# A change to a kernel

A Trainium2 kernel in raw Bass. Each change is traced through the code before it is run; then its result is given, and at the end why.

## The inputs

From the reference program:

~~~python
D_MODEL = 2048
BATCH = 1
SEQ = 256
DEPTH = 4
N_MIXERS = 4
N_SSD = (DEPTH + 3) // 4
N_FOX = (DEPTH + 2) // 4
N_MLA = (DEPTH + 1) // 4
N_S5 = DEPTH // 4
ALPHA = (2.0 * DEPTH) ** 0.25
BETA = (8.0 * DEPTH) ** -0.25
LN_EPS = 1e-5
RMS_EPS = 1e-6
Q_BLOCK = 128
SSD_EXPAND = 2
SSD_D_INNER = SSD_EXPAND * D_MODEL
SSD_HEADDIM = 64
SSD_HEADS = SSD_D_INNER // SSD_HEADDIM
SSD_GROUPS = 8
SSD_STATE = 128
SSD_CONV = 4
SSD_CHUNK = 128
SSD_CONV_DIM = SSD_D_INNER + 2 * SSD_GROUPS * SSD_STATE
SSD_IN_DIM = SSD_D_INNER + SSD_CONV_DIM + SSD_HEADS
DT_PROJ_SCALE = 0.1
FOX_HEADS = 16
FOX_HEAD_DIM = D_MODEL // FOX_HEADS
FOX_WIDTH = FOX_HEADS * FOX_HEAD_DIM
FOX_IN_DIM = 4 * FOX_WIDTH + FOX_HEADS
FGATE_PROJ_SCALE = 0.1
MLA_HEADS = 16
MLA_Q_RANK = 512
MLA_KV_RANK = 512
MLA_NOPE = 128
MLA_ROPE = 64
MLA_V = 128
MLA_WIDTH = MLA_HEADS * MLA_V
MLA_IN_DIM = MLA_Q_RANK + MLA_KV_RANK + MLA_ROPE + MLA_WIDTH
ROPE_BASE = 10000.0
S5_WIDTH = D_MODEL
S5_GROUP = 16
def setup_inputs(seed=0):
    out = dict(first_inputs(seed))
    for name, value in second_inputs(seed + 1).items():
        if name != "x":
            out[name + "_2"] = value
    return out
def setup_inputs(seed=0):
    import zlib
    import numpy as np
    out = dict(_drawn_inputs(seed))
    spreads = {}
    factors = {'ssd_conv_b': 5.59,
     'ssd_norm_w': 8.0,
     'mla_q_norm': 8.0,
     'mla_kv_norm': 8.0,
     's5_lambda_re': 64.0,
     's5_lambda_im': 64.0,
     's5_log_step': 64.0,
     's5_b_re': 64.0,
     's5_b_im': 64.0,
     's5_c_re': 64.0,
     's5_c_im': 64.0,
     's5_d': 6.666,
     's5_w_glu': 2.892,
     's5_b_glu': 8.0,
     'g_mix_2': 3.149,
     'diff_lambda_2': 4.531,
     'diff_subln_2': 5.566,
     'g_cross_2': 8.0,
     'g_mem_2': 8.0,
     'g_ffn_2': 4.094,
     'conv_b_2': 28.654,
     'g_final_2': 7.703}
    for name, (base, spread) in spreads.items():
        noise = np.random.default_rng([zlib.crc32(name.encode()), seed]).standard_normal(out[name].shape)
        drawn = base * np.exp(spread * noise) if base else spread * noise
        out[name] = jnp.asarray(drawn.astype(out[name].dtype))
    for name, factor in factors.items():
        out[name] = (out[name] * factor).astype(out[name].dtype)
    return out
~~~

## The kernel

This version passes the check below. Parts that the changes do not touch are left out, as marked.

~~~python
from contextlib import ExitStack
import numpy as np
import concourse.bass as bass
from concourse import mybir
F32 = mybir.dt.float32
F32R = mybir.dt.float32r
I32 = mybir.dt.int32
ACT = mybir.ActivationFunctionType
ALU = mybir.AluOpType
AX = mybir.AxisListType
P = 128
T = 256
TT = T // P
D = 2048
# ... lines 15 to 22 stand in the diff
NEG = -1e30
TWO_PI = 2 * np.pi
SSD_GROUPS, SSD_HEADS, SSD_INNER = 8, 64, 4096
E8 = SSD_HEADS // SSD_GROUPS
# ... lines 27 to 29 left out
FOX_SLOT = SSD_GROUPS * 16 + 1
MLA_SLOT = FOX_SLOT + 4 * 20 + 1
S5_SLOT = MLA_SLOT + 9 + 4 * 12
CKV_SLOT = S5_SLOT + 64
MIX_SLOT = CKV_SLOT + 8
CROSS_SLOT = MIX_SLOT + 8 * 12
FFN_SLOT = CROSS_SLOT + 8
SLOTS = FFN_SLOT + 11 * 12
def weight_stream(w):
    stream = np.zeros((SLOTS, P, SLOT), np.float32)
    at = [0]
# ... lines 41 to 111 left out
    for lo, hi in ((0, 3), (3, 4)):
# ... lines 113 to 123 left out
    for h in range(MIX_HEADS):
        q, step = mix_columns(h)
# ... lines 126 to 224 left out
class At:
    def __init__(self, first, step=0, it=None):
        self.first, self.step, self.it = first, step, it
    def plus(self, k):
        return At(self.first + k, self.step, self.it)
    def half(self):
        assert self.step % 2 == 0
        return At(self.first // 2, self.step // 2, self.it)
    def times(self, k):
        return At(self.first * k, self.step * k, self.it)
    def value(self):
        return self.first if self.it is None else self.it * self.step + self.first
def wait(engine, sem, at, k=0):
    at = at.plus(k) if isinstance(at, At) else At(at + k)
    if at.it is not None:
        assert at.step + at.first > 0
        engine.wait_ge(sem, at.value())
    elif at.first > 0:
        engine.wait_ge(sem, at.first)
class Claims:
    def __init__(self):
# ... lines 246 to 253 stand in the diff
        if self.it is None:
            self.used[pair] += 1
            return At(self.used[pair] - 1)
        self.local[pair] += 1
        return At(self.used[pair] - self.start * self.step[pair] + self.local[pair] - 1, self.step[pair], self.it)
def build(nc, a):
    with ExitStack() as keep:
        program(nc, a, keep)
def program(nc, a, keep):
    def sb(name, shape, dt=F32, within=keep):
        return within.enter_context(nc.sbuf_tensor(name, shape, dt))
    def sem(name):
        return keep.enter_context(nc.semaphore(name))
# ... lines 267 to 275 stand in the diff
    with ExitStack() as s:
        x5 = sb("x5", [P, 2, 4, 64], within=s)
# ... lines 278 to 290 left out
    small = sb("small", [P, KC, 64])
# ... lines 292 to 297 left out
    with ExitStack() as s:
        src = sb("src", [P, TT, D], within=s)
    with ExitStack() as s:
# ... lines 301 to 320 left out
        cw = sb("cw", [P, 5, 48], within=s)
        cwg = sb("cwg", [P, 5, 6], within=s)
        hrow = sb("hrow", [P, 64], within=s)
        hcol = sb("hcol", [64, 2], within=s)
        nw = sb("nw", [P, 32], within=s)
# ... lines 326 to 387 left out
    memory = (offs, rows2)
# ... lines 389 to 409 left out
    with ExitStack() as s:
# ... lines 411 to 420 left out
    COPIES = 32
    acs_dram = nc.dram_tensor("acs_scratch", [SSD_HEADS, T], F32, kind="Internal").ap()
# ... lines 423 to 429 stand in the diff
    free = [sem("pair0_free"), sem("pair1_free")]
    params_loaded = sem("params_loaded")
# ... lines 432 to 568 left out
    def slot_width(n):
        i = n.first + n.step * (n.it is not None)
        if i < 4 or i < FOX_SLOT - 16 and (i - 1) % 16 >= 12:
            return SLOT // 2
        r = n.first + n.step - MIX_SLOT
        if not 0 <= r < CROSS_SLOT - MIX_SLOT:
            return SLOT
        return 4 * 384 if r < 8 or (r - 8) % 12 < 8 else 2 * N
    EARLY = {x + LEAD for x in (FOX_SLOT, MLA_SLOT, S5_SLOT, MIX_SLOT, CROSS_SLOT, FFN_SLOT)}
# ... lines 578 to 593 stand in the diff
        for n in range(slot, slot + (1 if slot == S5_SLOT else 2)):
            low_in_halves(pool, n)
    def low_in_halves(pool, n):
        pool.wait_ge(hi_ready, n + 1)
        pool.wait_ge(lo_ready, n)
# ... lines 599 to 613 stand in the diff
                out = pairs[pair][tt][:, lo:hi]
                at = slice(tt * P, tt * P + P)
                start, stop = first and k == 0, last and k == chunks - 1
                nc.tensor.matmul(out, xh[:, k0 + k, at], wh[:, k, lo:hi], start=start, stop=False)
                nc.tensor.matmul(out, xh[:, k0 + k, at], wl[:, k, lo:hi], start=False, stop=False)
                ins = nc.tensor.matmul(out, xl[:, k0 + k, at], wh[:, k, lo:hi], start=False, stop=stop)
        if done:
            ins.then_inc(slots_used, 1)
# ... lines 622 to 630 stand in the diff
                at = slice(c * P, c * P + P)
                start, stop = s == 0 and k == 0 and c % 2 == 0, s == 3 and k == 3 and c % 2 == 1
                nc.tensor.matmul(out, wh[:, k, at], XH[:, 4 * s + k, :], start=start, stop=False)
                nc.tensor.matmul(out, wl[:, k, at], XH[:, 4 * s + k, :], start=False, stop=False)
                ins = nc.tensor.matmul(out, wh[:, k, at], XL[:, 4 * s + k, :], start=False, stop=stop)
        if ks[-1] == 3:
            ins.then_inc(slots_used, 1)
    def out_products_of(pe, claims, n, c, pair, chunks=4, first=0):
        wait(pe, free[pair], claims.claim(pair))
        products(pe, n.plus(c), chunks, N, pair, True, True, YH, YL, k0=first)
    def begin_half(pe, claims, slot, chunks, begun, c, upto):
        if begun[c] == 0 and c % 2 == 0:
            wait(pe, free[c // 2], claims.claim(c // 2))
        half_products(pe, At(slot + c), chunks, bank[c][:, :], 0, range(begun[c], upto))
        begun[c] = upto
    def last_products(pe, claims, slot, i, source, chunks=4, begun=(0, 0, 0, 0), turn_second=None, beside=None):
        for tt in range(TT):
            for c in range(4):
                if beside is not None:
                    beside(tt, c)
                if turn_second is not None and (tt, c) == (0, 2):
                    turn_second()
                if turn_second is not None and (tt, c) == (1, 0):
                    pe.wait_ge(yl_ready, SSD_GROUPS + 1)
                if c % 2 == 0 and (tt or not begun[c]):
                    wait(pe, free[c // 2], claims.claim(c // 2))
                rest = range(0 if tt else begun[c], chunks)
                half_products(pe, At(slot + c), chunks, bank[c][:, :], tt, rest).then_inc(slots_used if tt else half_done, 1)
                if tt == 1 and c == 2 and i is not None:
                    turn_groups(pe, i, source, 0, 2)
        if i is not None:
# ... lines 662 to 670 stand in the diff
            nc.tensor.matmul(out, YH[:, k, at], wl[:, k, :], start=False, stop=False)
            ins = nc.tensor.matmul(out, YL[:, k, at], wh[:, k, :], start=False, stop=k == chunks - 1)
        return ins
    def first_products(pe, claims, n, width, pair, i, source, ends=True):
        wait(pe, free[pair], claims.claim(pair))
        for s in range(2):
            pe.wait_ge(xl_ready, 8 * i + s + 1)
            products(pe, n.plus(s), 4, width, pair, s == 0, False, k0=4 * s, tts=(0,), done=False)
        turn_groups(pe, i, source, 4, 6)
        for s in range(2):
            pe.wait_ge(xl_ready, 8 * i + 4 + s + 1)
            products(pe, n.plus(s), 4, width, pair, s == 0, False, k0=4 * s, tts=(1,))
            turn_groups(pe, i, source, 6 + s, 7 + s)
        pe.wait_ge(xl_ready, 8 * i + 7)
        products(pe, n.plus(2), 4, width, pair, False, False, k0=8)
        pe.wait_ge(xl_ready, 8 * i + 8)
        if ends:
            products(pe, n.plus(3), 4, width, pair, False, True, k0=12)
    def add_half(dve, slot, tt, c):
# ... lines 690 to 692 left out
        else:
            dve.wait_ge(slots_used, slot + c + 1)
        at = acc[:, tt, c * N:c * N + N]
        ins = nc.vector.tensor_tensor(at, at, bank[c][:, :], ALU.add)
# ... lines 697 to 701 left out
    def add_out(dve, n, c, pair):
        wait(dve, slots_used, n, c + 1)
# ... lines 704 to 707 left out
    def evacuate(act, dst, pair, n, width=N):
        wait(act, slots_used, n, 1)
        for tt in range(TT):
            ins = nc.scalar.activation(dst[:, tt, 0:width], pairs[pair][tt][:, 0:width], ACT.Copy)
# ... lines 712 to 714 left out
    def ask(kind):
        asked[kind] += 1
# ... lines 717 to 725 stand in the diff
            ins = nc.tensor.matmul(out, wh[:, k, :], XL[:, k, :], start=False, stop=k == KC - 1)
        ins.then_inc(slots_used, 1)
# ... lines 728 to 730 left out
    def turn_groups(pe, i, source, lo, hi):
        for q in range(lo, hi):
# ... lines 733 to 739 left out
            for k in range(4):
                ins = nc.tensor.transpose(bank[4 + q % 4][:, k * P:k * P + P],
                                          rows_of(source, tt, slice((c + k) * P, (c + k + 1) * P)), ident)
            ins.then_inc(xt_done, 1)
    def turn_high(act, i, lo=0, hi=8):
        for q in range(lo, hi):
            tt, c = q // 4, 4 * (q % 4)
            if i == 5:
                act.wait_ge(slots_used, CKV_SLOT + 2 * (q % 4) + 2)
            act.wait_ge(xt_done, 8 * i + q + 1)
            nc.scalar.activation(XH[:, c:c + 4, tt * P:tt * P + P],
                                 bank[4 + q % 4][:, :].rearrange("p (k t) -> p k t", k=4), ACT.Copy).then_inc(xh_ready, 1)
    def turn_low(dve, i, lo=0, hi=8):
# ... lines 753 to 768 left out
    def last_out(dve, slot, i, norm, begun=False, low_second=None, beside=None):
# ... lines 770 to 784 left out
        if i is not None:
            turn_low(dve, i, 2, 6)
            dve.wait_ge(lo_ready, slot + 3 + LEAD)
# ... lines 788 to 841 left out
    def power(pool, count, lo=0, hi=TT):
# ... lines 843 to 853 left out
    loads = 0
# ... lines 855 to 863 left out
    def ssd_tensor(pe, claims):
# ... lines 865 to 884 left out
        def diagonal(g, c):
            wait(pe, m_ready, g.times(4), 2 * c + 2)
# ... lines 887 to 893 left out
        def group(g, n, first, last):
# ... lines 895 to 903 left out
            wait(pe, nat_ready, g.times(2), 1)
            wait(pe, y_read, g.times(3))
# ... lines 906 to 909 left out
            for k in range(6):
                for tt in range(TT):
                    source = natx[:, tt, k * P:k * P + P] if k < 4 else natbc[:, tt, (k - 4) * P:(k - 3) * P]
# ... lines 913 to 944 left out
            wait(pe, y_read, g.times(3), 1)
# ... lines 946 to 948 left out
                for s in range(4):
                    products(pe, n.plus(12 + s), 4, 256, 0, s == 0, s == 3, k0=4 * s)
# ... lines 951 to 960 stand in the diff
    def ssd_scalar(act):
        def time_steps_one():
# ... lines 963 to 972 left out
        def high_out(g):
            wait(act, yt_done, g, 1)
            for k in range(4):
                ins = nc.scalar.activation(YH[:, k, :], bank[6 + k // 2][:, (k % 2) * T:(k % 2) * T + T], ACT.Copy,
                                           scale=nwg(g, k))
            ins.then_inc(yh_ready, 1)
        def high_half(g, tt):
            wait(act, yt_done, g, 1 + tt)
            for k in range(4):
                lo = (k % 2) * T + tt * P
                ins = nc.scalar.activation(YH[:, k, tt * P:tt * P + P], bank[6 + k // 2][:, lo:lo + P], ACT.Copy,
# ... lines 984 to 989 left out
        def exps(g, k):
            wait(act, seg_ready, g.times(4), k + 1)
            nc.scalar.activation(decay[:, k % 2, :, :], decay[:, k % 2, :, :], ACT.Exp).then_inc(decay_ready, 1)
        def group(g, n, first, last):
# ... lines 994 to 1005 left out
            wait(act, ydiag_done, g.times(2))
# ... lines 1007 to 1011 left out
            nc.scalar.activation(bnat[:, :], bank[6][:, 0:P], ACT.Copy).then_inc(bnat_ready, 1)
# ... lines 1013 to 1027 left out
            nc.scalar.activation(state[:, :], bank[5][:, :], ACT.Copy, scale=0.25).then_inc(state_ready, 1)
# ... lines 1029 to 1052 left out
        split_high(act, At(3 + LEAD))
        time_steps_one()
# ... lines 1055 to 1062 stand in the diff
        last_splits(act, FOX_SLOT - 4, 1, True)
    def nwg(g, k):
        if g.it is None:
            return nw[:, 4 * g.first + k:4 * g.first + k + 1]
        return nw[:, bass.ds(g.it * 4 + (4 * g.first + k), 1)]
    def ssd_vector(dve):
        dve.wait_ge(params_loaded, 16 * 5)
        nc.vector.tensor_scalar(hrow[:, :], hrow[:, :], 0.5, None, ALU.mult)
        def time_steps(n):
            wait(dve, slots_used, n, 1)
# ... lines 1073 to 1100 left out
            ins.then_inc(dt_ready, 1)
            dve.drain()
        def heads(x, g, lo=0, n=E8):
            if g.it is None:
                return x[:, g.first * E8 + lo:g.first * E8 + lo + n]
            return x[:, bass.ds(g.it * E8 + (g.first * E8 + lo), n)]
        def wide(x):
            return x.unsqueeze(2).to_broadcast([P, E8, 64])
        def by_head(x):
            return x.rearrange("p (e c) -> p e c", c=64)
        def low_out(g):
# ... lines 1112 to 1137 left out
        def finish_last(g, n, o):
            wait(dve, nat_ready, g.times(2), 2)
# ... lines 1140 to 1147 left out
            wait(dve, ydiag_done, g.times(2), 2)
# ... lines 1149 to 1157 left out
        def seg(g, k):
            c, half = k // 2, k % 2
            dve.drain()
            if k == 0:
                wait(dve, arow_loaded, g.times(16), 16)
            for e in range(4):
                h = 4 * half + e
# ... lines 1165 to 1167 left out
        def weighted(g, k):
            c, half = k // 2, k % 2
            wait(dve, decay_ready, g.times(4), k + 1)
            nc.vector.tensor_tensor(em[:, c, 4 * half:4 * half + 4, :], decay[:, k % 2, :, :],
                                    cbm[:, c:c + 1, :].to_broadcast([P, 4, P]), ALU.mult).then_inc(m_ready, 1)
        def group(g, n, first, last):
            if not first:
                low_out(g.plus(-1))
            if g.it is None:
                xs = slice(4 * g.first, 4 * g.first + 4)
# ... lines 1178 to 1186 stand in the diff
                    nc.vector.tensor_copy(acsg[:, c, :], heads(acs[:, c, :], g))
            for s in range(2):
# ... lines 1189 to 1199 left out
            for j in range(4):
                for k in range(6):
                    b = bank[4 + k // 2][:, (k % 2) * T:(k % 2) * T + T]
                    if j == 0:
                        ins = nc.vector.tensor_scalar(xc[:, k, :], b, cwg[:, 3, k:k + 1], cwg[:, 4, k:k + 1],
                                                      ALU.mult, ALU.add)
                    else:
                        ins = nc.vector.scalar_tensor_tensor(xc[:, k, j:T], b[:, 0:T - j], cwg[:, 3 - j, k:k + 1],
# ... lines 1208 to 1258 left out
            wait(dve, ydiag_done, g.times(2), 1)
# ... lines 1260 to 1269 left out
            wait(dve, nat_ready, g.times(2), 2)
# ... lines 1271 to 1273 left out
            wait(dve, ydiag_done, g.times(2), 2)
# ... lines 1275 to 1294 left out
                    split_low(dve, n.plus(s + LEAD))
        for s in range(1, 3):
# ... lines 1297 to 1304 stand in the diff
        last_out(dve, FOX_SLOT - 4, 1, layer_norm(1), True, lambda: low_half(At(SSD_GROUPS - 1), 1))
    def load_decay_rows(pool, g):
        if g.it is None:
            rows = acs_dram[g.first * E8:g.first * E8 + E8, :]
        else:
            wait(pool, seg_ready, g.times(4))
            rows = acs_dram[bass.ds(g.times(E8).value(), E8), :]
        pool.dma_start(arow[:, :, :].rearrange("p h t -> p (h t)"),
                       rows.rearrange("h t -> (h t)").partition_broadcast(P)).then_inc(arow_loaded, 16)
    def ssd_pool(pool):
# ... lines 1315 to 1319 left out
        with pool.Fori(1, SSD_GROUPS) as it:
            load_decay_rows(pool, At(0, 1, it))
            power(pool, At(0, 1, it))
        for tt in range(TT):
            power(pool, At(SSD_GROUPS + tt), tt, tt + 1)
        served_pool[0] += SSD_GROUPS + 1
# ... lines 1326 to 1339 left out
        for j, at in enumerate((0, K_AT[kind])):
# ... lines 1341 to 1382 left out
    def head_to_sbuf(act, m, p, pair, n, kind):
        wait(act, slots_used, n, 1)
# ... lines 1385 to 1446 left out
        for q, lo, keys in ((0, 0, P), (1, P, T)):
            nc.vector.tensor_scalar(prob2[:, lo:lo + keys], prob2[:, lo:lo + keys], rsum[:, 1, q:q + 1], None, ALU.mult)
        dve.drain()
        for q, lo, keys in ((0, 0, P), (1, P, T)):
# ... lines 1451 to 1488 left out
    def head_low(dve, m, place, kind):
        wait(dve, headh_ready, m, 1)
        nc.vector.scalar_tensor_tensor(YL[:, place, :], bank[7][:, T:2 * T],
                                       subg[:, 0:1] if kind == "diff" else HEAD_SCALE[kind],
                                       YH[:, place, :].bitcast(F32), ALU.mult, ALU.subtract).then_inc(headl_ready, 1)
    def fox_tensor(pe, claims):
# ... lines 1495 to 1504 left out
        def body(m, n, first):
            o = 0
            for h in range(4):
# ... lines 1508 to 1531 left out
                if h == 1 and not first:
                    o = 4
                    wait(pe, headl_ready, m)
# ... lines 1535 to 1544 stand in the diff
        def begin(c, upto):
            begin_half(pe, claims, slot, chunks, begun, c, upto)
        turn_head(pe, At(m - 1))
        turn_qk(pe, At(m), m % 2, kind)
        if chunks == 4:
# ... lines 1550 to 1553 left out
        begin(0, chunks - 1)
        begin(1, chunks - 1)
        turn_probs(pe, At(m), kind)
        begin(2, chunks - 1)
        values(pe, At(m), m % 2, kind)
        begin(3, chunks - 1)
        turn_head(pe, At(m))
        pe.wait_ge(headl_ready, m + 1)
        last_products(pe, claims, slot, i, source, chunks, begun)
    def last_heads_scalar(act, m, kind, slot, i, places=4):
        place = m % places
# ... lines 1565 to 1569 left out
    def last_heads_vector(dve, m, kind, slot, i, norm, places=4):
        place = m % places
# ... lines 1572 to 1581 left out
    def fox_scalar(act):
# ... lines 1583 to 1588 left out
        def body(m, n, first):
            o = 0
            for h in range(4):
                p = h % 2
                before, two = not (first and h == 0), not (first and h < 2)
                for s in range(4):
                    split_high(act, n.plus(4 * h + s + o + LEAD))
                    if s == 0 and two:
                        head_high(act, m.plus(h - 2), (h - 2) % 4, "fox")
                    if s == 1 and before:
                        exponentials(act, m.plus(h - 1), "fox")
                head_to_sbuf(act, m.plus(h), p, p, n.plus(4 * h + 3 + o), "fox")
                if h == 0 and first:
                    split_high(act, n.plus(4 + LEAD))
                    forget_gates()
                    o = 1
                if h == 1 and not first:
                    o = 4
# ... lines 1607 to 1614 stand in the diff
            dve.wait_ge(params_loaded, 16 * 6)
            wait(dve, slots_used, n, 1)
# ... lines 1617 to 1642 left out
        def body(m, n, first):
            o = 0
            for h in range(4):
                p = h % 2
                before, two = not (first and h == 0), not (first and h < 2)
                for s in range(4):
                    split_low(dve, n.plus(4 * h + s + o + LEAD))
                    if s == 0 and two:
                        head_low(dve, m.plus(h - 2), (h - 2) % 4, "fox")
                    if s == 0 and before:
                        qk_to_sbuf(dve, m.plus(h - 1), "fox")
                    if s == 1 and before:
                        logits(dve, m.plus(h - 1), "fox")
                    if s == 2 and before:
                        probs_to_sbuf(dve, m.plus(h - 1), "fox")
                    if s == 3 and before:
                        head_output(dve, m.plus(h - 1), 1 - p, "fox", None)
                    if s == 0 and first and h == 1:
                        gate_columns()
                    if s == 0 and first and h == 3:
                        dve.wait_ge(cumk_loaded, 16)
                if h == 0 and first:
                    split_low(dve, n.plus(4 + LEAD))
                    forget_gates(n.plus(4))
                    o = 1
                if h == 1 and not first:
                    o = 4
                    for c in range(4):
# ... lines 1671 to 1678 stand in the diff
    PI_SAFE = 3.1415925
    def mla_tensor(pe, claims):
# ... lines 1681 to 1733 left out
        def body(m, n):
# ... lines 1735 to 1788 left out
    def mla_scalar(act):
# ... lines 1790 to 1809 left out
        for j in range(2):
            for tt in range(TT):
                act.wait_ge(lat_done, 2 * j + tt + 1)
                nc.scalar.activation(LH[:, 4 * j:4 * j + 4, tt * P:tt * P + P],
                                     bank[4 + 2 * j + tt][:, :].rearrange("p (k t) -> p k t", k=4),
                                     ACT.Copy).then_inc(lath_ready, 1)
# ... lines 1816 to 1833 left out
        def body(m, n):
            o = n.plus(10)
            split_high(act, n.plus(LEAD))
            head_high(act, m.plus(-3), 1, "mla")
            exponentials(act, m.plus(-2), "mla")
            split_high(act, n.plus(1 + LEAD))
            split_high(act, n.plus(2 + LEAD))
            head_to_sbuf(act, m, 0, 0, n, "mla")
            head_high(act, m.plus(-2), 2, "mla")
            exponentials(act, m.plus(-1), "mla")
            split_high(act, n.plus(3 + LEAD))
            split_high(act, n.plus(4 + LEAD))
            head_high(act, m.plus(-1), 3, "mla")
            head_to_sbuf(act, m.plus(1), 1, 0, n.plus(4), "mla")
            split_high(act, n.plus(5 + LEAD))
            wait(act, head_ready, m)
            evacuate(act, z4, 1, n.plus(5))
            exponentials(act, m, "mla")
            nc.scalar.activation(tz4, z4, ACT.Tanh, scale=0.5).then_inc(nat_ready, 1)
            for s in range(6, 10):
                split_high(act, n.plus(s + LEAD))
            exponentials(act, m.plus(1), "mla")
            split_high(act, o.plus(LEAD))
            head_to_sbuf(act, m.plus(2), 0, 0, o, "mla")
            head_high(act, m, 0, "mla")
            split_high(act, o.plus(1 + LEAD))
            head_to_sbuf(act, m.plus(3), 1, 1, o.plus(1), "mla")
# ... lines 1861 to 1880 left out
    def mla_vector(dve):
# ... lines 1882 to 1905 left out
        dve.wait_ge(slots_used, MLA_SLOT + 9)
# ... lines 1907 to 1964 left out
        def body(m, n, b):
# ... lines 1966 to 2128 left out
    def s5_scalar(act):
# ... lines 2130 to 2139 left out
        def ring(c):
            nc.scalar.activation(ring5[:, :, 1:64], co5[:, R4, 4 * c:4 * c + 4].unsqueeze(2).to_broadcast([P, 4, 63]),
                                 ACT.Copy).then_inc(ring_ready, 1)
# ... lines 2143 to 2173 left out
        def highs(q):
            nc.scalar.activation(XH[:, 4 * q:4 * q + 4, :], uy5[:, 4 * q:4 * q + 4, :], ACT.Copy).then_inc(y5h_ready, 1)
        def keep_z(b):
            act.wait_ge(slots_used, n + 16 + 4 * b + 4)
            pair = b % 2
            nc.scalar.activation(z5[:, 4 * b:4 * b + 4, :].rearrange("p c t -> p (c t)"),
                                 banks[:, 2 * pair:2 * pair + 2, :].rearrange("p b n -> p (b n)"),
                                 ACT.Copy).then_inc(free[pair], 1)
# ... lines 2182 to 2187 left out
        act.wait_ge(slots_used, n + 4)
# ... lines 2189 to 2193 left out
        for c in range(CHUNKS5):
            if c == 14:
                act.wait_ge(slots_used, n + 32)
# ... lines 2197 to 2209 left out
            if 2 <= c < 8:
                if c % 2 == 0:
                    act.wait_ge(slots_used, n + 4 * b + 4)
# ... lines 2213 to 2237 left out
        def glu(j, pair, last):
            nc.scalar.activation(tz5[:, :, :], z5[:, 4 * j:4 * j + 4, :], ACT.Tanh, scale=0.5).then_inc(ztanh_ready, 1)
            act.wait_ge(slots_used, n + last + 1)
# ... lines 2241 to 2245 left out
        def high_gated(j, last):
            act.wait_ge(o5_ready, j + 1)
            if last:
                act.wait_ge(slots_used, n + last)
            nc.scalar.activation(YH[:, :, :], q5[:, :, :], ACT.Copy).then_inc(o5h_ready, 1)
# ... lines 2251 to 2426 left out
    def s5_powers(pool):
# ... lines 2428 to 2448 left out
        half, sin1, re1, im1, t = tmp[:, SINH, :], tmp[:, SIN1, :], tmp[:, CRE, :], tmp[:, CIM, :], tmp[:, TMP, :]
# ... lines 2450 to 2572 left out
    def memory_pool(pool):
# ... lines 2574 to 2587 left out
        pool.wait_ge(slots_used, S5_SLOT + 48)
        store_rows((1,))
        pool.wait_ge(slots_used, S5_SLOT + 50)
# ... lines 2591 to 2593 left out
        pool.wait_ge(slots_used, S5_SLOT + 54)
# ... lines 2595 to 2605 left out
        for i in range(4):
            if i:
                pool.wait_ge(slots_used, CKV_SLOT - 4 + i)
# ... lines 2609 to 2615 left out
        for i in range(5, 8):
            pool.wait_ge(slots_used, CKV_SLOT - 2 + i)
# ... lines 2618 to 2620 left out
    def mix_tensor(pe, claims):
        def body(m, n, kind, before, first):
            for h in range(2):
                if first and h == 0:
                    first_products(pe, claims, n, 384, 0, 5, src)
                    continue
                wait(pe, free[h], claims.claim(h))
                one, two = not (first and h == 0), not first
                was = kind if h else before
                for s in range(4):
                    for part in ((0, 1), (2, 3)) if s == 0 else (range(4),):
                        products(pe, n.plus(4 * h + s), 4, 384, h, s == 0, s == 3, k0=4 * s, done=part[-1] == 3,
                                 only=part)
                        if part[-1] == 1 and one:
                            turn_qk(pe, m.plus(h - 1), 1 - h, was)
                    if s == 0 and one:
                        scores(pe, m.plus(h - 1), was)
                    if s == 1 and two:
                        turn_head(pe, m.plus(h - 2))
                    if s == 2 and one:
                        turn_probs(pe, m.plus(h - 1), was)
                    if s == 3 and one:
                        values(pe, m.plus(h - 1), 1 - h, was)
            if not first:
                wait(pe, headl_ready, m)
                for c in range(4):
                    out_products_of(pe, claims, n.plus(8), c, c % 2, 2)
        def loop(lo, hi, kind):
            with pe.Fori(lo, hi) as it:
                claims.loop(it, (3, 3), lo)
                body(At(MIX_HEAD, 2, it), At(MIX_SLOT - 4, 12, it), kind, kind, False)
                claims.end(hi - lo)
# ... lines 2653 to 2657 left out
    def mix_scalar(act):
        def body(m, n, kind, before, first):
            for h in range(2):
                was = kind if h else before
                for s in range(4):
                    split_high(act, n.plus(4 * h + s + LEAD))
                    if s == 1 and not (first and h == 0):
                        exponentials(act, m.plus(h - 1), was)
                    if s == 1 and not first:
                        head_high(act, m.plus(h - 2), h, before)
                head_to_sbuf(act, m.plus(h), h, h, n.plus(4 * h + 3), kind)
            if not first:
                for c in range(4):
                    split_high(act, n.plus(8 + c + LEAD))
# ... lines 2672 to 2678 left out
    def mix_vector(dve):
        def body(m, n, kind, before, first):
            for h in range(2):
                was = kind if h else before
                one = not (first and h == 0)
                for s in range(4):
                    if s == 0 and one:
                        qk_to_sbuf(dve, m.plus(h - 1), was)
                    if s == 2 and one and was == "diff":
                        mix_maps(dve, m.plus(h - 1))
                    if (h, s) == (0, 0) and not first:
                        split_low(dve, n.plus(LEAD - 1))
                    if not (first and (h, s) == (1, 3)):
                        split_low(dve, n.plus(4 * h + s + LEAD))
                    if s == 0 and one:
                        logits(dve, m.plus(h - 1), was)
                    if s == 1 and not first:
                        head_low(dve, m.plus(h - 2), h, before)
                    if s == 2 and one:
                        probs_to_sbuf(dve, m.plus(h - 1), was)
                    if s == 3 and one:
                        head_output(dve, m.plus(h - 1), 1 - h, was, None)
            if not first:
                for c in range(4):
                    if c < 3:
                        split_low(dve, n.plus(8 + c + LEAD))
                    add_out(dve, n.plus(8), c, c % 2)
# ... lines 2706 to 2766 left out
        first_products(pe, claims, n, N, 0, 6, src, ends=False)
        products(pe, n.plus(3), 4, N, 0, False, True, k0=12, tts=(0,), done=False).then_inc(cq_half, 1)
        products(pe, n.plus(3), 4, N, 0, False, True, k0=12, tts=(1,), done=False, only=(0, 1))
        turn_query(0)
        products(pe, n.plus(3), 4, N, 0, False, True, k0=12, tts=(1,), only=(2, 3))
# ... lines 2772 to 2785 left out
    def cross_scalar(act):
# ... lines 2787 to 2791 left out
        act.wait_ge(slots_used, CROSS_SLOT + 4)
        nc.scalar.activation(nat[:, 0, 1, :], bank[1][:, :], ACT.Copy).then_inc(free[0], 1)
# ... lines 2794 to 2803 left out
        nc.scalar.activation(YH[:, :, 0:P], column_bank(0).rearrange("p (h t) -> p h t", h=4), ACT.Copy).then_inc(coh_ready, 1)
# ... lines 2805 to 2807 left out
        nc.scalar.activation(YH[:, :, P:T], column_bank(1).rearrange("p (h t) -> p h t", h=4), ACT.Copy).then_inc(coh_ready, 1)
# ... lines 2809 to 2866 left out
    def ffn_tensor(pe, claims):
# ... lines 2868 to 2876 left out
        def body(i, n, first):
            if first:
                first_products(pe, claims, n, N, 0, 7, src)
            else:
                wait(pe, free[0], claims.claim(0))
                for s in range(4):
                    products(pe, n.plus(s), 4, N, 0, s == 0, s == 3, k0=4 * s)
                    if s == 0:
                        turn_up(i.plus(-1))
            u = n.plus(4)
            if not first:
                wait(pe, fl_ready, i)
                out_products_of(pe, claims, n.plus(4), 0, 1)
                u = n.plus(8)
            else:
                wait(pe, free[1], claims.claim(1))
                products(pe, u, 4, N, 1, True, False)
            wait(pe, gnat_ready, i, 1)
            wait(pe, gconv_ready, i)
            turn_block(natg, 4).then_inc(gT_done, 1)
            if not first:
                for c in range(1, 4):
                    out_products_of(pe, claims, n.plus(4), c, 1 - c % 2)
                wait(pe, free[1], claims.claim(1))
                products(pe, u, 4, N, 1, True, False)
            for s in range(1, 4):
                products(pe, u.plus(s), 4, N, 1, False, s == 3, k0=4 * s)
# ... lines 2904 to 2911 left out
    def ffn_scalar(act):
        def high(i):
            wait(act, hidden_ready, i, 1)
            nc.scalar.activation(YH[:, :, :], hh[:, :, :], ACT.Copy).then_inc(fh_ready, 1)
        def body(i, n, first):
            for s in range(4):
                split_high(act, n.plus(s + LEAD))
                if s == 1 and not first:
                    high(i.plus(-1))
            wait(act, gT_done, i)
            evacuate(act, natg, 0, n.plus(3))
            act.drain().then_inc(gnat_ready, 1)
            u = n.plus(4) if first else n.plus(8)
            if not first:
                for s in range(4, 8):
                    split_high(act, n.plus(s + LEAD))
            split_high(act, u.plus(LEAD))
            wait(act, gconv_ready, i, 1)
            nc.scalar.activation(tg[:, :, :], gc[:, :, :], ACT.Tanh, scale=0.5).then_inc(gtanh_ready, 1)
            for s in range(1, 4):
                split_high(act, u.plus(s + LEAD))
            wait(act, uT2_done, i)
            evacuate(act, natu, 1, u.plus(3))
            act.drain().then_inc(unat2_ready, 1)
# ... lines 2936 to 2940 left out
    def ffn_vector(dve):
# ... lines 2942 to 2949 left out
        def low(i):
            wait(dve, fh_ready, i, 1)
            nc.vector.tensor_tensor(YL[:, :, :], hh[:, :, :], YH[:, :, :].bitcast(F32), ALU.subtract).then_inc(fl_ready, 1)
        def body(i, n, first):
# ... lines 2954 to 2988 left out
            for s in range(1, 4):
                split_low(dve, u.plus(s + LEAD))
        body(At(0), At(FFN_SLOT), True)
        with dve.Fori(1, FF_BLOCKS) as it:
            body(At(0, 1, it), At(FFN_SLOT - 4, 12, it), False)
        hidden(At(FF_BLOCKS - 1))
        low(At(FF_BLOCKS - 1))
        last_out(dve, SLOTS - 4, None, rms_norm(9, acc, src))
    block = keep.enter_context(nc.Block())
    @block.sync
    def _(sp):
# ... lines 3000 to 3032 stand in the diff
        sp.wait_ge(out_stored, 32)
    @block.gpsimd
    def _(pool):
# ... lines 3036 to 3040 left out
        pool.dma_start(cw[:, :, :], a["ssd_taps"]).then_inc(params_loaded, 16)
        pool.dma_start(nw[:, :], a["ssd_norm"]).then_inc(params_loaded, 16)
# ... lines 3043 to 3045 left out
        norm_powers(pool, FOX_SLOT, 1)
# ... lines 3047 to 3125 left out
        claims = Claims()
# ... lines 3127 to 3139 left out
    data = arrays(inputs)
    ins = {f"in_{k}": np.ascontiguousarray(v) for k, v in data.items()}
# ... lines 3142 to 3147 left out
~~~

## The check

Each version is built for the chip and then run in the instruction-level simulator with its race detector on. The run must end, and the outputs must be finite and agree with the reference within bounds. A version can fail by a data race, a semaphore race, a deadlock, NaN or inf, wrong values, a read of memory that it has not written, or a refusal by the build. The simulator fills memory that was never written with NaN and refuses most reads of bytes that still belong to an earlier tile.

## Change 1, to the kernel above

~~~diff
--- before.py
+++ after.py
@@ -15,8 +15,9 @@
 KC = D // P
 N = 512
 SLOT = 4 * N
-RAWS = 2
+RING = 6
 PARTS = 4
+LOADS = 4
 LEAD = 3
 ALPHA = 8.0 ** 0.25
 LN_EPS, RMS_EPS = 1e-5, 1e-6
@@ -246,8 +247,8 @@
         self.used, self.local, self.step, self.it = [0, 0], [0, 0], (0, 0), None
     def loop(self, it, step, start=1):
         self.it, self.step, self.local, self.start = it, step, [0, 0], start
-    def end(self, iterations):
-        assert self.local == list(self.step), self.local
+    def end(self, iterations, bodies=1):
+        assert self.local == [bodies * s for s in self.step], self.local
         self.used = [u + iterations * s for u, s in zip(self.used, self.step)]
         self.loop(None, (0, 0))
     def claim(self, pair):
@@ -267,9 +268,10 @@
     acc = sb("acc", [P, TT, D])
     XH = sb("XH", [P, KC, T], F32R)
     XL = sb("XL", [P, KC, T], F32R)
-    raw = sb("raw", [P, RAWS, SLOT])
+    with ExitStack() as loads:
+        raw = sb("raw", [P, RING, SLOT], F32, loads)
+    WL = sb("WL", [P, RING, SLOT], F32R)
     WH = sb("WH", [P, PARTS, SLOT], F32R)
-    WL = sb("WL", [P, PARTS, SLOT], F32R)
     gain = sb("gain", [P, D])
     offs = sb("offs", [P, D])
     con = sb("con", [P, CONSTS])
@@ -423,7 +425,7 @@
     cum_dram = nc.dram_tensor("cum_scratch", [FOX_HEADS, T], F32, kind="Internal").ap()
     turns_dram = nc.dram_tensor("turns_scratch", [16, P, T], F32, kind="Internal").ap()
     rvec_dram = nc.dram_tensor("rvec_scratch", [COPIES, MIX_HEADS, N], F32, kind="Internal").ap()
-    raw_loaded = [sem(f"raw_loaded{i}") for i in range(RAWS)]
+    raw_loaded = [sem(f"raw_loaded{i}") for i in range(LOADS)]
     hi_ready = sem("hi_ready")
     lo_ready = sem("lo_ready")
     slots_used = sem("slots_used")
@@ -578,16 +580,16 @@
     def split_high(act, n, early=False):
         if n.it is None and (n.first >= SLOTS or (n.first in EARLY and not early)):
             return
-        wait(act, raw_loaded[n.first % RAWS], n.half().times(16), 16)
+        wait(act, raw_loaded[n.first % LOADS], n.plus(-(n.first % LOADS)).times(4), 16)
         wait(act, slots_used, n, 1 - PARTS)
         at = slice(0, slot_width(n))
-        nc.scalar.activation(WH[:, n.first % PARTS, at], raw[:, n.first % RAWS, at], ACT.Copy).then_inc(hi_ready, 1)
+        nc.scalar.activation(WH[:, n.first % PARTS, at], raw[:, n.first % RING, at], ACT.Copy).then_inc(hi_ready, 1)
     def split_low(dve, n, early=False):
         if n.it is None and (n.first >= SLOTS or (n.first in EARLY and not early)):
             return
         wait(dve, hi_ready, n, 1)
         at = slice(0, slot_width(n))
-        nc.vector.tensor_tensor(WL[:, n.first % PARTS, at], raw[:, n.first % RAWS, at],
+        nc.vector.tensor_tensor(WL[:, n.first % RING, at], raw[:, n.first % RING, at],
                                 WH[:, n.first % PARTS, at].bitcast(F32), ALU.subtract).then_inc(lo_ready, 1)
     def first_lows(pool, slot, r):
         pool.wait_ge(src_ready, 4 * (r - 1) + 2)
@@ -599,15 +601,15 @@
         half = slot_width(At(n)) // 2
         for lo in (0, half):
             at = slice(lo, lo + half)
-            ins = nc.gpsimd.tensor_tensor(WL[:, n % PARTS, at], raw[:, n % RAWS, at],
+            ins = nc.gpsimd.tensor_tensor(WL[:, n % RING, at], raw[:, n % RING, at],
                                           WH[:, n % PARTS, at].bitcast(F32), ALU.subtract)
         ins.then_inc(lo_ready, 1)
     def products(pe, n, chunks, width, pair, first, last, xh=XH, xl=XL, k0=0, cols=None, done=True, only=None,
                  tts=range(TT)):
         wait(pe, lo_ready, n, 1)
-        place = n.first % PARTS
+        place, low = n.first % PARTS, n.first % RING
         wh = WH[:, place, 0:chunks * width].rearrange("p (k n) -> p k n", k=chunks)
-        wl = WL[:, place, 0:chunks * width].rearrange("p (k n) -> p k n", k=chunks)
+        wl = WL[:, low, 0:chunks * width].rearrange("p (k n) -> p k n", k=chunks)
         lo, hi = cols or (0, width)
         for k in only or range(chunks):
             for tt in tts:
@@ -622,9 +624,9 @@
         return ins
     def products_across(pe, n, pair, s, ks=range(4)):
         wait(pe, lo_ready, n, 1)
-        place = n.first % PARTS
+        place, low = n.first % PARTS, n.first % RING
         wh = WH[:, place, :].rearrange("p (k n) -> p k n", k=4)
-        wl = WL[:, place, :].rearrange("p (k n) -> p k n", k=4)
+        wl = WL[:, low, :].rearrange("p (k n) -> p k n", k=4)
         for k in ks:
             for c in range(4):
                 out = banks[:, 2 * pair + c // 2, (c % 2) * T:(c % 2) * T + T]
@@ -662,9 +664,9 @@
             turn_groups(pe, i, source, 2, 4)
     def half_products(pe, n, chunks, out, tt, ks):
         wait(pe, lo_ready, n, 1)
-        place = n.first % PARTS
+        place, low = n.first % PARTS, n.first % RING
         wh = WH[:, place, 0:chunks * N].rearrange("p (k n) -> p k n", k=chunks)
-        wl = WL[:, place, 0:chunks * N].rearrange("p (k n) -> p k n", k=chunks)
+        wl = WL[:, low, 0:chunks * N].rearrange("p (k n) -> p k n", k=chunks)
         at = slice(tt * P, tt * P + P)
         for k in ks:
             nc.tensor.matmul(out, YH[:, k, at], wh[:, k, :], start=k == 0, stop=False)
@@ -717,9 +719,9 @@
         return asked[kind]
     def narrow_products(pe, n, out):
         wait(pe, lo_ready, n, 1)
-        place = n.first % PARTS
+        place, low = n.first % PARTS, n.first % RING
         wh = WH[:, place, :].rearrange("p (k n) -> p k n", k=KC)
-        wl = WL[:, place, :].rearrange("p (k n) -> p k n", k=KC)
+        wl = WL[:, low, :].rearrange("p (k n) -> p k n", k=KC)
         for k in range(KC):
             nc.tensor.matmul(out, wh[:, k, :], XH[:, k, :], start=k == 0, stop=False)
             nc.tensor.matmul(out, wl[:, k, :], XH[:, k, :], start=False, stop=False)
@@ -951,10 +953,11 @@
         first_products(pe, claims, At(0), 256, 0, 0, acc)
         narrow_products(pe, At(4), bank[7][:, 0:T])
         group(At(0), At(5), True, False)
-        with pe.Fori(1, SSD_GROUPS - 1) as it:
+        with pe.Fori(1, SSD_GROUPS - 3, 3) as it:
             claims.loop(it, (4, 3))
-            group(At(0, 1, it), At(1, 16, it), False, False)
-            claims.end(SSD_GROUPS - 2)
+            for i in range(3):
+                group(At(i, 1, it), At(1 + 16 * i, 16, it), False, False)
+            claims.end(SSD_GROUPS - 2, 3)
         group(At(SSD_GROUPS - 1), At(1 + 16 * (SSD_GROUPS - 1)), False, True)
         pe.wait_ge(yl_ready, SSD_GROUPS)
         last_products(pe, claims, FOX_SLOT - 4, 1, acc, turn_second=lambda: turn_half(At(SSD_GROUPS - 1), 1))
@@ -1055,8 +1058,9 @@
         split_high(act, At(4 + LEAD))
         time_steps_two()
         group(At(0), At(5), True, False)
-        with act.Fori(1, SSD_GROUPS - 1) as it:
-            group(At(0, 1, it), At(1, 16, it), False, False)
+        with act.Fori(1, SSD_GROUPS - 3, 3) as it:
+            for i in range(3):
+                group(At(i, 1, it), At(1 + 16 * i, 16, it), False, False)
         group(At(SSD_GROUPS - 1), At(1 + 16 * (SSD_GROUPS - 1)), False, True)
         split_high(act, At(FOX_SLOT - 4 + LEAD))
         high_half(At(SSD_GROUPS - 1), 1)
@@ -1178,9 +1182,9 @@
                 bc = slice(32 + g.first, 48, 8)
                 nc.vector.tensor_copy(cwg[:, :, 4:6], cw[:, :, bc])
             else:
-                xs = bass.ds(g.it * 4, 4)
+                xs = bass.ds(g.it * 4 + 4 * g.first, 4)
                 for j in range(2):
-                    nc.vector.tensor_copy(cwg[:, :, 4 + j:5 + j], cw[:, :, bass.ds(g.it + (32 + 8 * j), 1)])
+                    nc.vector.tensor_copy(cwg[:, :, 4 + j:5 + j], cw[:, :, bass.ds(g.it + (g.first + 32 + 8 * j), 1)])
             nc.vector.tensor_copy(cwg[:, :, 0:4], cw[:, :, xs])
             if not first:
                 for c in range(TT):
@@ -1297,8 +1301,9 @@
             split_low(dve, At(s + LEAD))
         time_steps(At(4))
         group(At(0), At(5), True, False)
-        with dve.Fori(1, SSD_GROUPS - 1) as it:
-            group(At(0, 1, it), At(1, 16, it), False, False)
+        with dve.Fori(1, SSD_GROUPS - 3, 3) as it:
+            for i in range(3):
+                group(At(i, 1, it), At(1 + 16 * i, 16, it), False, False)
         group(At(SSD_GROUPS - 1), At(1 + 16 * (SSD_GROUPS - 1)), False, True)
         asked["pow"] += SSD_GROUPS + 1
         split_low(dve, At(FOX_SLOT - 4 + LEAD))
@@ -1535,10 +1540,8 @@
                     for c in range(4):
                         out_products_of(pe, claims, n.plus(8), c, c % 2)
         body(At(0), At(FOX_SLOT), True)
-        with pe.Fori(1, 4) as it:
-            claims.loop(it, (4, 4))
-            body(At(0, 4, it), At(FOX_SLOT - 3, 20, it), False)
-            claims.end(3)
+        for b in range(1, 4):
+            body(At(4 * b), At(FOX_SLOT - 3 + 20 * b), False)
         last_heads_tensor(pe, claims, FOX_HEADS - 1, "fox", MLA_SLOT - 4, 2, acc)
     def last_heads_tensor(pe, claims, m, kind, slot, i, source, chunks=4, begun=None):
         begun = begun or [0, 0, 0, 0]
@@ -1607,8 +1610,8 @@
                     for c in range(4):
                         split_high(act, n.plus(8 + c + LEAD))
         body(At(0), At(FOX_SLOT), True)
-        with act.Fori(1, 4) as it:
-            body(At(0, 4, it), At(FOX_SLOT - 3, 20, it), False)
+        for b in range(1, 4):
+            body(At(4 * b), At(FOX_SLOT - 3 + 20 * b), False)
         last_heads_scalar(act, FOX_HEADS - 1, "fox", MLA_SLOT - 4, 2)
     def fox_vector(dve):
         def forget_gates(n):
@@ -1671,8 +1674,8 @@
                         split_low(dve, n.plus(8 + c + LEAD))
                         add_out(dve, n.plus(8), c, c % 2)
         body(At(0), At(FOX_SLOT), True)
-        with dve.Fori(1, 4) as it:
-            body(At(0, 4, it), At(FOX_SLOT - 3, 20, it), False)
+        for b in range(1, 4):
+            body(At(4 * b), At(FOX_SLOT - 3 + 20 * b), False)
         last_heads_vector(dve, FOX_HEADS - 1, "fox", MLA_SLOT - 4, 2, layer_norm(2))
     MAGIC = 1.5 * 2.0 ** 23
     PI_1, PI_2, PI_3 = 6.28125, 0.0019350051879882812, 3.0199159819e-07
@@ -3000,33 +3003,32 @@
         def load_x(tt):
             sp.dma_start(acc[:, tt, :], a["x"][tt * P:tt * P + P, :]).then_inc(x_loaded[tt], 16)
         def load(n):
-            buffer, width = n.first % RAWS, slot_width(n)
-            if n.it is not None or n.first >= RAWS:
-                wait(sp, lo_ready, n, 1 - RAWS)
+            width = slot_width(n)
+            if n.it is not None or n.first >= RING:
+                wait(sp, slots_used, n, 1 - RING)
+            if n.it is not None or n.first >= LOADS:
+                wait(sp, hi_ready, n, 1 - LOADS)
             source = a["stream"][n.first:n.first + 1] if n.it is None else a["stream"][bass.ds(n.value(), 1)]
-            sp.dma_start(raw[:, buffer, 0:width],
-                         source[:, :, 0:width].rearrange("s p n -> (s p) n")).then_inc(raw_loaded[buffer], 16)
+            sp.dma_start(raw[:, n.first % RING, 0:width],
+                         source[:, :, 0:width].rearrange("s p n -> (s p) n")).then_inc(raw_loaded[n.first % LOADS], 16)
+        def load_each(first, after):
+            for n in range(first, after):
+                load(At(n))
         def load_run(first, period, count):
             with sp.Fori(0, count) as it:
                 for s in range(period):
                     load(At(first + s, period, it))
         load_x(0)
-        for n in range(RAWS):
-            load(At(n))
+        load_each(0, 2)
         load_x(1)
-        for n in range(RAWS, 17):
-            load(At(n))
-        load_run(17, 16, SSD_GROUPS - 2)
-        load(At(113))
-        load_run(114, 2, (MIX_SLOT - 114) // 2)
-        for n in range(MIX_SLOT - MIX_SLOT % 2, MIX_SLOT + 8):
-            load(At(n))
+        load_each(2, 17)
+        load_run(17, 48, (SSD_GROUPS - 2) // 3)
+        load_each(113, 119)
+        load_run(119, 12, 18)
+        load_each(335, MIX_SLOT + 8)
         load_run(MIX_SLOT + 8, 12, MIX_HEADS // 2 - 1)
-        for n in range(CROSS_SLOT - 4, CROSS_SLOT):
-            load(At(n))
-        load_run(CROSS_SLOT, 2, (SLOTS - CROSS_SLOT) // 2)
-        for n in range(SLOTS - (SLOTS - CROSS_SLOT) % 2, SLOTS):
-            load(At(n))
+        load_each(CROSS_SLOT - 4, FFN_SLOT)
+        load_run(FFN_SLOT, 12, 11)
         for tt in range(TT):
             sp.wait_ge(src_ready, 32 + 2 * tt + 2)
             sp.dma_start(a["y"][tt * P:tt * P + P, :], src[:, tt, :]).then_inc(out_stored, 16)
~~~

### Trace

1. The hunks in order.
 - Constants: `RAWS = 2` goes; `RING = 6` and `LOADS = 4` arrive.
 - `Claims.end` gains `bodies`.
 - `raw` becomes `[P, 6, SLOT]` in its own closed `ExitStack`; `WL` grows from 4 to 6 places and is allocated next.
 - `raw_loaded` becomes four semaphores.
 - `split_high` waits with a new formula and reads `raw[n.first % RING]`; `split_low` and the Pool split write `WL[n.first % RING]`.
 - `products`, `products_across`, `half_products` and `narrow_products` read `WL` at `n.first % RING`.
 - The SSD loops on PE, Activation and Vector take three groups per trip, with shifted `cw` columns.
 - The fox loops are unrolled.
 - `load` waits on `slots_used` and `hi_ready`; the load runs are recut.

2. Space and overlay. Before: raw 2, WH 4, WL 4 places of 8 KiB, 80 KiB. `raw` now leaves its scope before `WL` is allocated with equal size, so the two are meant to share 48 KiB; with WH 32 the total is again 80 KiB. The low split is then in place, `WL[b] = raw[b] - WH`, at equal indices element by element. There is no growth.

3. Is a buffer reloaded too early, when the indices agree? Load n waits `slots_used >= n - 5`, so PE has finished slot n-6, which had the same residue mod 6. PE finishing it required `lo_ready` and hence `hi_ready`. The overlay is closed by `wait(sp, slots_used, n, 1 - RING)`.

4. Can DMA increments mix? `raw_loaded[n % 4]` is awaited at `(n - n % 4) * 4 + 16`. Slot 5 gives 32 and slot 20 gives 96 (loads 0, 4, 8, 12, 16, 20). Load n waits `hi_ready >= n - 3`, so slot n-4 has been awaited before the same semaphore rises again. One transfer is in flight per semaphore, as the Trainium skill's DMA page demands for a full count of 16. This part holds.

5. Loop counts. `Fori(1, 5, 3)` gives it = 1 and 4; with i = 0..2 the groups are 1..6. `At(1 + 16 * i, 16, it)` gives 17, 33, 49, then 65, 81, 97. Group 7 begins at 113. Claims: the local counts are 12 and 9, matching 3 times (4, 3); `used` rises by 6 times the step, as six groups need. The `cw` index `g.it * 4 + 4 * g.first` gives 4, 8, 12 for it = 1, which is correct. `slot_width` on the SP side uses first 17+s, step 48: at most 112, still below 113, with the same residue mod 16 as the consumers. Widths agree.

6. Load coverage: 0..16, 17..112 (48 times 2), 113..118, 119..334 (12 times 18), 335..350, then 351 in steps of 12 up to CROSS_SLOT-5, four slots, up to FFN_SLOT, and 132 to SLOTS. Nothing is skipped. All loader strides are multiples of 12, so a loader's compile-time residues mod 6 and mod 4 hold on every trip.

7. Do consumers name the same buffer as the loader? The buffer is `n.first % RING`, where `first` is the value at it = 0. The loader uses `At(17 + s, 48, it)` with it from 0, so `first` is the true first slot. The SSD consumers use `At(1 + 16 * i, 16, it)` with it starting at 1: the true slot is `first + 16`, then `first + 64`. Mod 4 both offsets vanish, so `WH` and `raw_loaded` are right. Mod 6 they are 4 and 4, not 0.
 - Slot 17: the loader uses buffer 17 % 6 = 5; the looped consumer names 1 % 6 = 1.
 - Slot 20: the loader uses 2; a looped `n.plus(LEAD)` has first 4, buffer 4.
 - Slot 65, second trip: the loader's first is 17, buffer 5; the consumer again names 1.
 The stride of 48 makes the residue constant between trips, but the constant is wrong by 4.

8. Does another line correct that? `slot_width` adds `n.step` only for widths. `products` takes `low = n.first % RING` directly, and both splits index directly. `At.plus` changes only `first`. Nothing printed adds the start of the loop.

9. Does it cause an unordered access, or only wrong data? Take Activation's split of slot 20 on the first trip. It waits for `raw_loaded[0] >= 96` and `slots_used >= 17`, then reads `raw[4]`. The loader's slot 22 goes into `raw[22 % 6 = 4]`, waiting `slots_used >= 17` and `hi_ready >= 19`. Neither requires the split of slot 20, which gives `hi_ready` 21. Load 22 can therefore be writing buffer 4 while Activation reads it. Activation's `raw_loaded[0]` wait covers slot 20's load, not that of 22, which uses index 2. Nothing orders the pair.

10. A second pair, at the handover into the loop. The lead of 3 means group 0 splits slots through 19 with constant `At`, judging from the loop's own use of `s + LEAD`; some group lines are left out. PE's first looped slot 17 reads `WL[1]` after `lo_ready >= 18`. The loader writes slot 19 to `raw[1]` after `slots_used >= 14` and `hi_ready >= 16`, and Vector writes `WL[1]` for 19 after `hi_ready >= 20`, which needs `slots_used >= 16`. None of these waits for slot 17 to be consumed. Vector's write can overlap PE's read of the same bytes.

11. Other loops. Mix uses `At(MIX_SLOT - 4, 12, it)` and FFN `At(FFN_SLOT - 4, 12, it)`, both from 1: the offset of 12 is 0 mod 6 and mod 4. Fox is constant: `FOX_SLOT - 3 + 20 * b`, 146 for b = 1, with its true residue. The MLA loop start is left out and is not judged.

12. Semaphores count true slots, since `value()` includes `it`, so progress does not depend on the wrong residue. No deadlock arises from it. Values would also be wrong, because slot 20's weights are taken from another slot's buffer, but the unordered buffer accesses arise at the same place and the race detector is on. The forecast is a data race on the shared `raw`/`WL` ring in the first looped SSD group, with wrong values as the next candidate.

Verdict before the run: it fails with a data race (chance of passing: 4 in 100).

### Result

The version read memory that it had not written, or went out of bounds.

~~~text
RuntimeError: Attempt to read data for sbuf tensor WL (id: 10) accessed memory that's potentially conflicting with
  - raw (line 265, 
~~~

## Trying a fix

Steps 7 and 10 found it. The read of `WL` meets bytes that belong to `raw`: looped slot 17 names place 1, which load 19 fills, while its own place is 5. The message is cut after "line 265," and names neither engine nor place. The index needs the first trip's slot.

~~~diff
--- before.py
+++ after.py
@@ -236,4 +236,6 @@
     def value(self):
         return self.first if self.it is None else self.it * self.step + self.first
+    def ring(self):
+        return (self.first + self.step * (self.it is not None)) % RING
 def wait(engine, sem, at, k=0):
     at = at.plus(k) if isinstance(at, At) else At(at + k)
@@ -584,5 +586,5 @@
         wait(act, slots_used, n, 1 - PARTS)
         at = slice(0, slot_width(n))
-        nc.scalar.activation(WH[:, n.first % PARTS, at], raw[:, n.first % RING, at], ACT.Copy).then_inc(hi_ready, 1)
+        nc.scalar.activation(WH[:, n.first % PARTS, at], raw[:, n.ring(), at], ACT.Copy).then_inc(hi_ready, 1)
     def split_low(dve, n, early=False):
         if n.it is None and (n.first >= SLOTS or (n.first in EARLY and not early)):
@@ -590,5 +592,5 @@
         wait(dve, hi_ready, n, 1)
         at = slice(0, slot_width(n))
-        nc.vector.tensor_tensor(WL[:, n.first % RING, at], raw[:, n.first % RING, at],
+        nc.vector.tensor_tensor(WL[:, n.ring(), at], raw[:, n.ring(), at],
                                 WH[:, n.first % PARTS, at].bitcast(F32), ALU.subtract).then_inc(lo_ready, 1)
     def first_lows(pool, slot, r):
@@ -608,5 +610,5 @@
                  tts=range(TT)):
         wait(pe, lo_ready, n, 1)
-        place, low = n.first % PARTS, n.first % RING
+        place, low = n.first % PARTS, n.ring()
         wh = WH[:, place, 0:chunks * width].rearrange("p (k n) -> p k n", k=chunks)
         wl = WL[:, low, 0:chunks * width].rearrange("p (k n) -> p k n", k=chunks)
@@ -625,5 +627,5 @@
     def products_across(pe, n, pair, s, ks=range(4)):
         wait(pe, lo_ready, n, 1)
-        place, low = n.first % PARTS, n.first % RING
+        place, low = n.first % PARTS, n.ring()
         wh = WH[:, place, :].rearrange("p (k n) -> p k n", k=4)
         wl = WL[:, low, :].rearrange("p (k n) -> p k n", k=4)
@@ -665,5 +667,5 @@
     def half_products(pe, n, chunks, out, tt, ks):
         wait(pe, lo_ready, n, 1)
-        place, low = n.first % PARTS, n.first % RING
+        place, low = n.first % PARTS, n.ring()
         wh = WH[:, place, 0:chunks * N].rearrange("p (k n) -> p k n", k=chunks)
         wl = WL[:, low, 0:chunks * N].rearrange("p (k n) -> p k n", k=chunks)
@@ -720,5 +722,5 @@
     def narrow_products(pe, n, out):
         wait(pe, lo_ready, n, 1)
-        place, low = n.first % PARTS, n.first % RING
+        place, low = n.first % PARTS, n.ring()
         wh = WH[:, place, :].rearrange("p (k n) -> p k n", k=KC)
         wl = WL[:, low, :].rearrange("p (k n) -> p k n", k=KC)
~~~

With step 16, `ring()` adds 16 to the looped SSD slot: 17 and 65 both give place 5, as the loader has. Steps of 12 in the mix and FFN loops keep their places, and constant slots add nothing. Counts and space are unchanged. The MLA loop start is left out; it is safe if its step is 12, which is likely. Left-out lines of the three-group body, or of the unrolled fox body, could still hide a second fault. Passing is likely. Chance of passing: 84 in 100.

The patched version failed with a data race.

~~~text
RaceCondition: Single-core race (core 0)
READ(gc) without proper synchronization with prior op WRITE(gc) which is DVE instruction #3107, but this READ is only synchronized with DVE instructions through #3106.
Prior Instruction I-8967 : DVE TensorScalarPtr wait:S[gtanh_ready]>=R[DVE_tmp_8923] out=[dt.float32@gc_set:[[1024, 128], [1, 1024]]] in=[dt.float32@tg_set:[[1024, 128], [1, 1024]], 1, dt.float32@gc_set:[[1024, 128], [1, 1024]]] op0=AluOpType.add reverse0=False op1=AluOpType.mult reverse1=False apply_transpose=False is_tensor_scalar_addr=False is_scalar_tensor_tensor=True is_tensor_tensor_scan=False negate_second_output=False 
[cut]
~~~

### A second try, on top of the first

The ring fault is gone; a fault it hid now shows, in the FFN. Vector #3107 writes `gc` after waiting on `gtanh_ready`; a later read is ordered only after #3106. The message is cut before the reader, likely the last `hidden`, after three splits. The old `load` waited `lo_ready >= n - 1`, so `hi_ready >= n + 1` also proved Vector's split n-2 finished: split u+6 proved u+4, hence `gc`. Now `wait(sp, slots_used, n, 1 - RING)` and `wait(act, slots_used, n, 1 - PARTS)` prove split n-4 at most: u+2. PE's last product proves u+3, still before `gc`. The repair has to order Vector's write before its read. Restoring the loader's wait would undo the decoupling; a drain at the body's end covers every trip and the last `hidden`.

~~~diff
--- before.py
+++ after.py
@@ -2994,4 +2994,5 @@
             for s in range(1, 4):
                 split_low(dve, u.plus(s + LEAD))
+            dve.drain()
         body(At(0), At(FFN_SLOT), True)
         with dve.Fori(1, FF_BLOCKS) as it:
~~~

Every Vector write of a trip, `gc` included, is finished before the next trip's reads and before `hidden(At(FF_BLOCKS - 1))`. The drain waits only for Vector's own earlier instructions, which have all met their waits, so it adds no cycle, count or space. The run had reached the FFN, so earlier sections are likely clean. What remains is a read of `gc` inside the left-out lines, or another dependency in the tail that leaned on the loader's old wait. Chance of passing: 83 in 100.

The patched version passed the check.

The passing run confirms that both faults are closed: `ring()` cures the place, and the drain orders the `gc` write before its later reads. No chip ran the patched version. That the last `hidden` reads `gc` remains a guess at left-out lines. The drain runs in every trip, perhaps more order than needed. `load` still uses `n.first % RING`, right only while its loop steps are multiples of 6. `ring()` adds one step, so it is right for a loop that starts at 1 if the slots that pass per trip are a multiple of 6, or where the step is a multiple of 6.

## Why change 1 failed

Both sides must name one place per slot. The loader's loops start at 0 and its `first` is the true first slot, so a consumer's `first % RING` agrees with it only if the loop's start times its step is a multiple of the ring. The slots that pass per trip must be a multiple of the ring too. That comes from the code. Before the change the skipped 16 vanished mod 2 and mod 4, and `raw` and `WL` had bytes of their own. The refusal comes from the checker's ownership rule. The overlay stays, so the repair does not silence the check.

A chip would be harmed by this fault too: PE would multiply by another slot's bytes.

The second fault has another rule: a wait can carry order that its own line does not need. The loader's `lo_ready` wait reached Vector again through `raw_loaded` and `hi_ready`, and so reported Vector's own recent work. The Trainium skill's VectorE page says that the engine's pipeline flush does not make a read after its own write safe; its measured stale reads were of consecutive instructions, and one instruction between removed them. If the reader is the last `hidden`, splits lie between, and harm on a chip is not shown, but the program needs the order.

The trace in hindsight. Step 7 found the wrong place, and step 10 an access that fits the message. Step 12 then went wrong: "the unordered buffer accesses arise at the same place and the race detector is on". It assumed that the race report comes first.

Step 2 had noted that `raw` and `WL` are meant to share 48 KiB, but no step asked under which name the bytes were last written. That question was answerable: once slot 19's load has landed, and until Vector's split of slot 19 writes the place as `WL`, a read as `WL` is refused however it is ordered.

Step 9 missed the same point: before load 22, place 4 holds slot 16's `WL` data, so a read as `raw[4]` would meet foreign bytes as well. Step 12 ranked only wrong values next, leaving the ownership refusal out altogether. Step 9's pair is gone from the patched version: slot 20 names place 2, and load 26 into it waits for `slots_used` 21.

Step 3 checked that the new waits protect the ring, but no step asked what else the removed `lo_ready` wait had ordered. The data race in the FFN, far from the ring, came from there. The distance by which the proof shrank, from split n-2 to split n-4, could be counted from printed lines; the exact read of `gc` could not.

Step 6 also misstated two bounds: `MIX_SLOT` is 339, so `load_each(335, MIX_SLOT + 8)` covers 335..346 and the next run starts at 347, not 351. Its finding that nothing is skipped still holds.

Step 11 says that the mix loop starts at 1, but its start is the argument `lo`, whose calls are left out. Its finding holds for any start, since 12 is a multiple of 6 and of 4.

To carry over. When a ring's size changes and places are named by a compile-time `first % RING`, check that the slots skipped by the loop's start are a multiple of the ring, or are added to the place, and that the slots that pass per trip are a multiple of the ring. If two tensors share the ring's bytes, ask under which name each place was last written before ranking a race above an ownership refusal. When a wait is replaced, follow what it proved through every later wait, back to the engine that raised the semaphore.
